# Scalar-engine schedule for copying the layer-0 modulation rows inside the mLSTM unit loop

A Trainium2 kernel in raw Bass, reviewed for correctness before it was run.

## The reference

~~~python
import math
import jax, jax.numpy as jnp
from jax import lax
import numpy as np
D_MODEL = 1024
BATCH = 1
SEQ = 512
DEPTH = 2
GRID_W = 64
CTX_LEN = 256
HEAD_DIM = 64
NA_HEADS = 4
NA_WIN_R = 8
NA_WIN_C = 16
ML_HEADS = 4
ML_CONV = 3
ML_CHUNK = 128
MLA_HEADS = 8
MLA_NOPE = 64
MLA_ROPE = 32
MLA_V = 64
Q_LORA = 384
KV_LORA = 256
NA_W = NA_HEADS * HEAD_DIM
ML_W = ML_HEADS * HEAD_DIM
MLA_W = MLA_HEADS * MLA_V
D_MIX = NA_W + ML_W + MLA_W
D_FF = -(-8 * D_MODEL // (3 * 256)) * 256
ROPE_BASE = 10000.0
EPS = 1e-6
Q_BLOCK = 128
NA_SCALE = HEAD_DIM ** -0.5
MLA_SCALE = (MLA_NOPE + MLA_ROPE) ** -0.5
IN_SPLITS = (NA_W, NA_W, NA_W, ML_W, ML_W, ML_W, ML_W, 4 * ML_HEADS, Q_LORA, KV_LORA, MLA_ROPE)
IN_OFFSETS = tuple(sum(IN_SPLITS[:i + 1]) for i in range(len(IN_SPLITS) - 1))
D_IN = sum(IN_SPLITS)
kernel_name = 'hybrid_na_mlstm_mla_dit_block'
def rms_norm(x, g):
    xf = x.astype(jnp.float32)
    y = xf * lax.rsqrt(jnp.mean(xf * xf, axis=-1, keepdims=True) + EPS)
    return (y * g).astype(x.dtype)
def modulation(cond, w_mod, b_mod):
    m = jax.nn.silu(cond) @ w_mod + b_mod
    return jnp.split(m, 6, axis=-1)
def modulate(x, g, shift, scale):
    return rms_norm(x, g) * (1.0 + scale[:, None, :]) + shift[:, None, :]
def swiglu(h, w_in, w_out):
    a, b = jnp.split(h @ w_in, 2, axis=-1)
    return (jax.nn.silu(a) * b) @ w_out
def flat_heads(a):
    return a.reshape(a.shape[0], a.shape[1], -1)
def axial_rope(n_tok, dim):
    n_freq = dim // 4
    inv = ROPE_BASE ** (-jnp.arange(n_freq, dtype=jnp.float32) / n_freq)
    t = jnp.arange(n_tok, dtype=jnp.int32)
    row = (t // GRID_W).astype(jnp.float32)
    col = (t % GRID_W).astype(jnp.float32)
    ang = jnp.concatenate([row[:, None] * inv, col[:, None] * inv], axis=-1)
    return jnp.cos(ang), jnp.sin(ang)
def apply_rope(x, cos, sin):
    half = x.shape[-1] // 2
    x1, x2 = x[..., :half], x[..., half:]
    cs = cos[:, None, :].astype(x.dtype)
    sn = sin[:, None, :].astype(x.dtype)
    return jnp.concatenate([x1 * cs - x2 * sn, x1 * sn + x2 * cs], axis=-1)
def attend(q, k, v, scale):
    s = jnp.einsum('bqhd,bkhd->bhqk', q, k).astype(jnp.float32) * scale
    p = jax.nn.softmax(s, axis=-1).astype(v.dtype)
    return jnp.einsum('bhqk,bkhd->bqhd', p, v)
def blocked_attention(q, k, v, scale):
    B, T, H, d = q.shape
    nb = T // Q_BLOCK
    qb = q.reshape(B, nb, Q_BLOCK, H, d).swapaxes(0, 1)
    ob = lax.map(lambda qi: attend(qi, k, v, scale), qb)
    return ob.swapaxes(0, 1).reshape(B, T, H, v.shape[-1])
def na_project(p, qk_gain):
    B, T, _ = p[0].shape
    q = rms_norm(p[0].reshape(B, T, NA_HEADS, HEAD_DIM), qk_gain[0])
    k = rms_norm(p[1].reshape(B, T, NA_HEADS, HEAD_DIM), qk_gain[1])
    v = p[2].reshape(B, T, NA_HEADS, HEAD_DIM)
    return q, k, v
def neighbourhood_attention(q, k, v, k_ctx, v_ctx, rpb):
    B, S, H, d = q.shape
    rows = S // GRID_W
    wr = min(NA_WIN_R, rows)
    qg, kg, vg = (a.reshape(B, rows, GRID_W, H, d) for a in (q, k, v))
    cols = np.arange(GRID_W)
    col_start = np.clip(cols - NA_WIN_C // 2, 0, GRID_W - NA_WIN_C)
    col_idx = col_start[:, None] + np.arange(NA_WIN_C)
    dc = col_idx - cols[:, None] + (NA_WIN_C - 1)
    n_loc = wr * NA_WIN_C
    def row_block(r):
        rs = jnp.clip(r - NA_WIN_R // 2, 0, rows - wr)
        q_r = lax.dynamic_index_in_dim(qg, r, axis=1, keepdims=False)
        k_w = lax.dynamic_slice_in_dim(kg, rs, wr, axis=1)[:, :, col_idx]
        v_w = lax.dynamic_slice_in_dim(vg, rs, wr, axis=1)[:, :, col_idx]
        dr = rs - r + jnp.arange(wr) + (NA_WIN_R - 1)
        bias = rpb[:, dr][:, :, dc].transpose(0, 2, 1, 3)
        s_loc = jnp.einsum('bchd,brcjhd->bhcrj', q_r, k_w).astype(jnp.float32) * NA_SCALE + bias
        s_ctx = jnp.einsum('bchd,bkhd->bhck', q_r, k_ctx).astype(jnp.float32) * NA_SCALE
        s = jnp.concatenate([s_loc.reshape(B, H, GRID_W, n_loc), s_ctx], axis=-1)
        p = jax.nn.softmax(s, axis=-1).astype(v.dtype)
        p_loc = p[..., :n_loc].reshape(B, H, GRID_W, wr, NA_WIN_C)
        p_ctx = p[..., n_loc:]
        return (jnp.einsum('bhcrj,brcjhd->bchd', p_loc, v_w)
                + jnp.einsum('bhck,bkhd->bchd', p_ctx, v_ctx))
    out = lax.map(row_block, jnp.arange(rows, dtype=jnp.int32))
    return out.swapaxes(0, 1).reshape(B, S, H, d)
def short_conv(x, w, b):
    K = w.shape[0]
    T = x.shape[1]
    xp = jnp.pad(x, ((0, 0), (K // 2, K - 1 - K // 2), (0, 0)))
    y = b + xp[:, 0:T] * w[0]
    for j in range(1, K):
        y = y + xp[:, j:j + T] * w[j]
    return jax.nn.silu(y)
def to_heads(a, H):
    B, T, _ = a.shape
    return a.reshape(B, T, H, -1).transpose(0, 2, 1, 3)
def mlstm_project(p, conv_w, conv_b, gate_b):
    qk = short_conv(jnp.concatenate([p[3], p[4]], axis=-1), conv_w, conv_b)
    q, k = jnp.split(qk, 2, axis=-1)
    q = to_heads(q, ML_HEADS).astype(jnp.float32)
    k = to_heads(k, ML_HEADS).astype(jnp.float32) * (HEAD_DIM ** -0.5)
    v = to_heads(p[5], ML_HEADS).astype(jnp.float32)
    gates = (p[7] + gate_b).astype(jnp.float32)
    return q, k, v, gates
def mlstm_chunkwise(q, k, v, log_i, log_f, state):
    B, H, T, d = q.shape
    L = ML_CHUNK
    nc = T // L
    def to_chunks(a):
        return jnp.moveaxis(a.reshape(B, H, nc, L, *a.shape[3:]), 2, 0)
    xs = (to_chunks(q), to_chunks(k), to_chunks(v), to_chunks(log_i), to_chunks(log_f))
    causal = np.tril(np.ones((L, L), dtype=bool))
    def step(carry, inp):
        C, n, m = carry
        qi, ki, vi, li, lf = inp
        b = jnp.cumsum(lf, axis=-1)
        g = b + m[..., None]
        D = jnp.where(causal, b[..., :, None] - b[..., None, :] + li[..., None, :], -jnp.inf)
        m_t = jnp.maximum(g, jnp.max(D, axis=-1))
        w_inter = jnp.exp(g - m_t)
        qk = jnp.einsum('bhtd,bhsd->bhts', qi, ki) * jnp.exp(D - m_t[..., None])
        num = (w_inter[..., None] * jnp.einsum('bhvk,bhtk->bhtv', C, qi)
               + jnp.einsum('bhts,bhsv->bhtv', qk, vi))
        den = w_inter * jnp.einsum('bhk,bhtk->bht', n, qi) + jnp.sum(qk, axis=-1)
        h = num / jnp.maximum(jnp.abs(den), jnp.exp(-m_t))[..., None]
        bL = b[..., -1]
        a = bL[..., None] - b + li
        m_new = jnp.maximum(bL + m, jnp.max(a, axis=-1))
        decay = jnp.exp(bL + m - m_new)
        wk = jnp.exp(a - m_new[..., None])
        C_new = decay[..., None, None] * C + jnp.einsum('bhs,bhsv,bhsk->bhvk', wk, vi, ki)
        n_new = decay[..., None] * n + jnp.einsum('bhs,bhsk->bhk', wk, ki)
        return (C_new, n_new, m_new), h
    state, hc = lax.scan(step, state, xs)
    return jnp.moveaxis(hc, 0, 2).reshape(B, H, T, d), state
def mlstm_bidir(q, k, v, gates, state_f, state_b):
    i_f, f_f, i_b, f_b = (g.transpose(0, 2, 1) for g in jnp.split(gates, 4, axis=-1))
    h_f, st_f = mlstm_chunkwise(q, k, v, i_f, jax.nn.log_sigmoid(f_f), state_f)
    flip = lambda a: jnp.flip(a, axis=2)
    h_b, st_b = mlstm_chunkwise(flip(q), flip(k), flip(v), flip(i_b), flip(jax.nn.log_sigmoid(f_b)), state_b)
    return h_f + flip(h_b), st_f, st_b
def mlstm_output(h, o, head_gain):
    B, H, T, d = h.shape
    hn = rms_norm(h.transpose(0, 2, 1, 3), head_gain)
    out = hn * jax.nn.sigmoid(o.reshape(B, T, H, d).astype(jnp.float32))
    return out.reshape(B, T, H * d).astype(o.dtype)
def mla_project(p, gq, gkv, w_uq, w_ukv, qk_gain, rope):
    B, T, _ = p[8].shape
    q = (rms_norm(p[8], gq) @ w_uq).reshape(B, T, MLA_HEADS, MLA_NOPE + MLA_ROPE)
    kv = (rms_norm(p[9], gkv) @ w_ukv).reshape(B, T, MLA_HEADS, MLA_NOPE + MLA_V)
    k_nope, v = kv[..., :MLA_NOPE], kv[..., MLA_NOPE:]
    k_rope = jnp.broadcast_to(p[10][:, :, None, :], (B, T, MLA_HEADS, MLA_ROPE))
    q = rms_norm(q, qk_gain[0])
    k = rms_norm(jnp.concatenate([k_nope, k_rope], axis=-1), qk_gain[1])
    if rope is not None:
        cos, sin = rope
        q = jnp.concatenate([q[..., :MLA_NOPE], apply_rope(q[..., MLA_NOPE:], cos, sin)], axis=-1)
        k = jnp.concatenate([k[..., :MLA_NOPE], apply_rope(k[..., MLA_NOPE:], cos, sin)], axis=-1)
    return q, k, v
def setup_inputs(seed: int = 0) -> dict:
    key = jax.random.key(seed)
    ks = jax.random.split(key, 24)
    D = D_MODEL
    def nrm(k, shape, s):
        return jax.random.normal(k, shape, jnp.float32) * s
    lin = jnp.linspace(3.0, 6.0, ML_HEADS, dtype=jnp.float32)
    zer = jnp.zeros((ML_HEADS,), jnp.float32)
    gate_base = jnp.concatenate([zer, lin, zer, lin])[None, :]
    return {
        'x': nrm(ks[0], (BATCH, SEQ, D), 1.0),
        'c': nrm(ks[1], (BATCH, D), 1.0),
        'ctx': nrm(ks[2], (BATCH, CTX_LEN, D), 1.0),
        'c_ctx': nrm(ks[3], (D,), 1.0),
        'w_mod': nrm(ks[4], (DEPTH, D, 6 * D), 0.5 * D ** -0.5),
        'b_mod': nrm(ks[5], (DEPTH, 6 * D), 0.02),
        'g_mix': 1.0 + nrm(ks[6], (DEPTH, D), 0.05),
        'g_ffn': 1.0 + nrm(ks[7], (DEPTH, D), 0.05),
        'w_in': nrm(ks[8], (DEPTH, D, D_IN), D ** -0.5),
        'b_gate': gate_base + nrm(ks[9], (DEPTH, 4 * ML_HEADS), 0.1),
        'na_qk_gain': 1.0 + nrm(ks[10], (DEPTH, 2, HEAD_DIM), 0.05),
        'na_rpb': nrm(ks[11], (DEPTH, NA_HEADS, 2 * NA_WIN_R - 1, 2 * NA_WIN_C - 1), 0.2),
        'ml_conv_w': nrm(ks[12], (DEPTH, ML_CONV, 2 * ML_W), ML_CONV ** -0.5),
        'ml_conv_b': nrm(ks[13], (DEPTH, 2 * ML_W), 0.02),
        'ml_head_gain': 1.0 + nrm(ks[14], (DEPTH, ML_HEADS, HEAD_DIM), 0.05),
        'mla_gq': 1.0 + nrm(ks[15], (DEPTH, Q_LORA), 0.05),
        'mla_gkv': 1.0 + nrm(ks[16], (DEPTH, KV_LORA), 0.05),
        'w_uq': nrm(ks[17], (DEPTH, Q_LORA, MLA_HEADS * (MLA_NOPE + MLA_ROPE)), Q_LORA ** -0.5),
        'w_ukv': nrm(ks[18], (DEPTH, KV_LORA, MLA_HEADS * (MLA_NOPE + MLA_V)), KV_LORA ** -0.5),
        'mla_qk_gain': 1.0 + nrm(ks[19], (DEPTH, 2, MLA_NOPE + MLA_ROPE), 0.05),
        'w_out': nrm(ks[20], (DEPTH, D_MIX, D), D_MIX ** -0.5),
        'w_ffn_in': nrm(ks[21], (DEPTH, D, 2 * D_FF), D ** -0.5),
        'w_ffn_out': nrm(ks[22], (DEPTH, D_FF, D), D_FF ** -0.5),
    }
def reference(x, c, ctx, c_ctx, w_mod, b_mod, g_mix, g_ffn, w_in, b_gate, na_qk_gain, na_rpb,
              ml_conv_w, ml_conv_b, ml_head_gain, mla_gq, mla_gkv, w_uq, w_ukv, mla_qk_gain,
              w_out, w_ffn_in, w_ffn_out):
    B, S, _ = x.shape
    rope = axial_rope(S, MLA_ROPE)
    zero_state = (jnp.zeros((B, ML_HEADS, HEAD_DIM, HEAD_DIM), jnp.float32),
                  jnp.zeros((B, ML_HEADS, HEAD_DIM), jnp.float32),
                  jnp.zeros((B, ML_HEADS), jnp.float32))
    xl, xc = x, ctx
    for l in range(DEPTH):
        need_ctx = l < DEPTH - 1
        sh1, sc1, gt1, sh2, sc2, gt2 = modulation(c, w_mod[l], b_mod[l])
        csh1, csc1, cgt1, csh2, csc2, cgt2 = modulation(c_ctx[None, :], w_mod[l], b_mod[l])
        pl = jnp.split(modulate(xl, g_mix[l], sh1, sc1) @ w_in[l], IN_OFFSETS, axis=-1)
        pc = jnp.split(modulate(xc, g_mix[l], csh1, csc1) @ w_in[l], IN_OFFSETS, axis=-1)
        qa_l, ka_l, va_l = na_project(pl, na_qk_gain[l])
        qa_c, ka_c, va_c = na_project(pc, na_qk_gain[l])
        oa_l = neighbourhood_attention(qa_l, ka_l, va_l, ka_c, va_c, na_rpb[l])
        qb_c, kb_c, vb_c, gb_c = mlstm_project(pc, ml_conv_w[l], ml_conv_b[l], b_gate[l])
        qb_l, kb_l, vb_l, gb_l = mlstm_project(pl, ml_conv_w[l], ml_conv_b[l], b_gate[l])
        hb_c, st_f, st_b = mlstm_bidir(qb_c, kb_c, vb_c, gb_c, zero_state, zero_state)
        hb_l, _, _ = mlstm_bidir(qb_l, kb_l, vb_l, gb_l, st_f, st_b)
        ob_l = mlstm_output(hb_l, pl[6], ml_head_gain[l])
        qc_l, kc_l, vc_l = mla_project(pl, mla_gq[l], mla_gkv[l], w_uq[l], w_ukv[l], mla_qk_gain[l], rope)
        qc_c, kc_c, vc_c = mla_project(pc, mla_gq[l], mla_gkv[l], w_uq[l], w_ukv[l], mla_qk_gain[l], None)
        oc_l = blocked_attention(qc_l, jnp.concatenate([kc_l, kc_c], axis=1),
                                 jnp.concatenate([vc_l, vc_c], axis=1), MLA_SCALE)
        mix_l = jnp.concatenate([flat_heads(oa_l), ob_l, flat_heads(oc_l)], axis=-1) @ w_out[l]
        xl = xl + gt1[:, None, :] * mix_l
        xl = xl + gt2[:, None, :] * swiglu(modulate(xl, g_ffn[l], sh2, sc2), w_ffn_in[l], w_ffn_out[l])
        if need_ctx:
            oa_c = attend(qa_c, ka_c, va_c, NA_SCALE)
            ob_c = mlstm_output(hb_c, pc[6], ml_head_gain[l])
            oc_c = attend(qc_c, kc_c, vc_c, MLA_SCALE)
            mix_c = jnp.concatenate([flat_heads(oa_c), ob_c, flat_heads(oc_c)], axis=-1) @ w_out[l]
            xc = xc + cgt1[:, None, :] * mix_c
            xc = xc + cgt2[:, None, :] * swiglu(modulate(xc, g_ffn[l], csh2, csc2), w_ffn_in[l], w_ffn_out[l])
    return xl
_drawn_inputs = setup_inputs
def setup_inputs(seed=0):
    import zlib
    import numpy as np
    out = dict(_drawn_inputs(seed))
    spreads = {}
    factors = {'g_mix': 6.633,
     'na_qk_gain': 8.0,
     'na_rpb': 8.0,
     'ml_conv_b': 36.826,
     'ml_head_gain': 8.0,
     'mla_gq': 8.0,
     'mla_gkv': 8.0,
     'mla_qk_gain': 8.0}
    for name, (base, spread) in spreads.items():
        noise = np.random.default_rng([zlib.crc32(name.encode()), seed]).standard_normal(out[name].shape)
        drawn = base * np.exp(spread * noise) if base else spread * noise
        out[name] = __import__('jax').numpy.asarray(drawn.astype(out[name].dtype))
    for name, factor in factors.items():
        out[name] = (out[name] * factor).astype(out[name].dtype)
    return out
~~~

## The kernel before

This version deadlocked:

~~~text
DeadlockException: Deadlock detected!
simulate(): machine quiescent with 17 timeline(s) still parked — deadlock:
  core 0 I-1204: parked on SemWait { wait: SyncWait { sync_type: semaphore, id: 132, ant_name: Some("mod_halves"), wait_mode: sem_ge_imm, wait_value: Some(48), wait_reg: None }, receive_overhead_ns: 4 }
  core 0 I-16600: parked on SemWait { wait: SyncWait { sync_type: semaphore, id: 168, ant_name: Some("ml_scalar"), wait_mode: sem_ge_imm, wait_value: Some(26), wait_reg: None }, receive_overhead_ns: 7 }
  core 0 I-16601: parked on DeviceAcquire { device: Engine { engine: DVE, component: WAIT_STAGE }, role: OTHER, parts: DeviceParts { mask: 65535, mode: 0 } }
  core 0 I-16603: parked on DeviceAcquire { device: Engine { engine: DVE, component: WAIT_STAGE }, role: OTHER, parts: DeviceParts { mask: 65535, mode: 0 } }
  core 0 I-16604: parked on DeviceAcquire { device: Engine { engine: DVE, component: WAIT_STAGE }, role: OTHER, parts: DeviceParts { mask: 65535, mode: 0 } }
  core 0 I-16606: parked on DeviceAcquire { device: Engine { engine: DVE, component: WAIT_STAGE }, role: OTHER, parts: DeviceParts { mask: 65535, mode: 0 } }
  core 0 I-16608: parked on DeviceAcquire { device: Engine { engine: DVE, component: WAIT_STAGE }, role: OTHER, parts: DeviceParts { mask: 65535, mode: 0 } }
  core 0 I-16610: parked on DeviceAcquire { device: Engine { engine: DVE, component: WAIT_STAGE }, role: OTHER, parts: DeviceParts { mask: 65535, mode: 0 } }
[cut]
~~~

Parts that the change does not touch are left out, as marked.

~~~python
import concourse.bass as bass
from concourse import mybir
from contextlib import ExitStack
import numpy as np
D_MODEL, SEQ, CTX_LEN, DEPTH = 1024, 512, 256, 2
TOK = CTX_LEN + SEQ
GRID_W, HEAD_DIM = 64, 64
NA_HEADS, NA_WIN_R, NA_WIN_C = 4, 8, 16
ML_HEADS, ML_CHUNK = 4, 128
MLA_HEADS, NOPE, ROPE, V_DIM = 8, 64, 32, 64
QK_DIM = NOPE + ROPE
Q_LORA, KV_LORA = 384, 256
D_FF = -(-8 * D_MODEL // (3 * 256)) * 256
GRID_R = SEQ // GRID_W
EPS, ROPE_BASE = 1e-6, 10000.0
P = 128
KT = D_MODEL // P
TT = TOK // P
CT = CTX_LEN // P
NG = 4 * ML_HEADS
NDR = 2 * NA_WIN_R - 1
NDC = 2 * NA_WIN_C - 1
NEG = -1.0e30
UW = 1024
NA_V, NA_QK, NA_OUT = 0, 2, 6
ML_G, ML_QK, ML_O, ML_V, ML_QK1 = 8, 9, 11, 13, 15
MA_CKV, MA_CQ, MA_KR, ML_OUT, MA_V, MA_HEAD, MA_OUT = 17, 19, 22, 23, 25, 26, 30
FF0 = 34
FF_GROUPS = (8, 8, 6)
assert sum(FF_GROUPS) * P == D_FF
FF_IN, FF_OUT = [], []
# ... lines 32 to 36 left out
UNITS = _u
RAW = 4
MODU = 12
MODC = 2 * MODU
MOD_HEAD = 8
MOD_GATE = 12
RING = 3
RING_AT = 20832
C_GMIX, C_GFFN, C_BMOD = 0, 8, 16
C_NAQ, C_NAK = 64, 66
C_GI, C_GF, C_GM = 67, 68, 69
C_CONV = 70
C_HG = 86
C_CQ, C_CKV = 88, 91
C_MQ, C_MK = 93, 94
NCOL = 95
# ... lines 53 to 56 left out
def build(nc, x_t, c_t, w_mod, w_stream, cols, rpb, c_f32, c_rope, c_gate, c_dir, out):
    fp32, fp32r, bf16 = mybir.dt.float32, mybir.dt.float32r, mybir.dt.bfloat16
    ALU, ACT, AX = mybir.AluOpType, mybir.ActivationFunctionType, mybir.AxisListType
    es = ExitStack()
    with es:
        def sb(name, shape, dt=fp32, stack=es):
            return stack.enter_context(nc.sbuf_tensor(name, shape, dt))
        def sem(name):
            return es.enter_context(nc.semaphore(name))
# ... lines 66 to 88 left out
        psum = es.enter_context(nc.psum_tensor("psum", [P, 8 * 512], fp32))
# ... lines 90 to 145 left out
        RNG, NRM, NA, ML, MA, FF = (scope(f) for f in (ring_scope, norm_scope, na_scope, ml_scope, ma_scope, ff_scope))
# ... lines 147 to 158 left out
        act_chain, dve_chain = sem("act_chain"), sem("dve_chain")
        mod_c, mod_row, mod_tr, mod_add = (sem(x) for x in ("mod_halves", "mod_rows", "mod_turned", "mod_added"))
        sq_done, sq_used, st_done = sem("sq_done"), sem("sq_used"), sem("st_done")
        r_done, t_done, h_hi, h_lo = sem("r_done"), sem("t_done"), sem("h_hi"), sem("h_lo")
# ... lines 163 to 180 left out
        HG = D_FF // P
# ... lines 182 to 190 left out
        XPL = 8 * (3 + len(FF_GROUPS))
# ... lines 192 to 216 left out
        PLAN = att_plan()
        NAJ = {(l, pr, j): 4 * l + 2 * pr + j for l in range(DEPTH) for pr in range(2) for j in range(2)}
        SMALLS = {(k, l): 16 * (2 * l + n) for l in range(DEPTH) for k, n in (("na", 1), ("ml", 2))}
        CHUNKS = (list(range(TT)), list(range(CT))[::-1] + list(range(CT, TT))[::-1])
# ... lines 221 to 225 left out
        MLU = 2 * ML_HEADS
        MOD_ML = MOD_GATE + 8
# ... lines 228 to 232 left out
        MAQ = [f"q{j}" for j in range(3)]
        MAJ = ["k0", "k1"] + MAQ
        T_ = counts(lambda full: ml_each(
# ... lines 236 to 240 left out
        A_ = counts(lambda full: ml_each(
# ... lines 242 to 246 left out
        D_ = counts(lambda full: ml_each(
# ... lines 248 to 298 left out
        RINGS = ring_order()
        RING_BANKS = (0, 1, 2, 6)
        K_PS = psum[:, 512 * 4 + 256:512 * 6]
        Q_PS = psum[:, 512 * 3:512 * 3 + TOK]
        AV_BANK = 7
        XQ, CQ = slice(0, SEQ), slice(SEQ, TOK)
# ... lines 305 to 315 left out
        def _(sp):
# ... lines 317 to 350 left out
            for n in range(MOD_GATE, MODC):
                for h in range(2 * n, 2 * n + 2):
                    load_mod(0, h)
                if n < MOD_ML:
                    load(ML_G + RAW + n - MOD_GATE)
            loads(ML_G + RAW + MOD_ML - MOD_GATE, FF0 + 4)
            sp.wait_ge(pe_phase, 8)
            for j in range(HG):
# ... lines 359 to 388 left out
        def _(act):
            A = nc.scalar.activation
# ... lines 391 to 393 left out
                ins.then_inc(act_chain, 1)
                act.wait_ge(act_chain, chain[0])
            def hi(u, q, first=False):
                if isinstance(u, int):
                    act.wait_ge(raw_full[q % RAW], 16 * (u // RAW + 1))
                if not first:
                    act.wait_ge(w_used, u - 1)
                A(whi[:, q % 2, :], raw[:, q % RAW, :], ACT.Copy).then_inc(hi_done, 1)
            def his(upto):
                while hi_next[0] < min(upto, DEPTH * UNITS):
                    hi(hi_next[0], hi_next[0], first=hi_next[0] < 2)
                    hi_next[0] += 1
            def barrier(next_unit):
                his(next_unit + 2)
                nph[0] += 1
                act.drain().then_inc(act_phase, 1)
                act.wait_ge(pe_phase, nph[0])
                act.wait_ge(dve_phase, nph[0])
            def rsqrt_of(dst, src, scale):
                n = dst.shape[0]
                seq(A(dst, src, ACT.Ln, bias=eps[0:n, 0:1], scale=scale))
                return A(dst, dst, ACT.Exp, scale=-0.5)
            def exp_ln_table():
                nc.scalar.preload_act_table_set("natural_log_exp_and_others")
            def small(dst, src):
                smalls[0] += 16
                act.dma_start(dst, src).then_inc(small_in, 16)
            def mod_row_of(l, n, src):
                e = l * MODC + n
                act.wait_ge(mod_c, 2 * (e + 1))
                if e >= 2:
                    act.wait_ge(mod_tr, e - 1)
                A(mrow[:, 256 * (e % 2):256 * (e % 2) + 256], src, ACT.Copy).then_inc(mod_row, 1)
            def norm_phase(l, which, full):
                exp_ln_table()
                n0 = 16 * l + 8 * which
                q0 = 0 if full else CTX_LEN
                for k in range(KT):
                    if l == 0 and which == 0:
                        act.wait_ge(xin[k], 16)
                    if which:
                        his(u0(l, MA_OUT) + k // 2 + 3)
                        act.wait_ge(x_free, 2 + l * XPL + 2 * KT + k + 1)
                    if k >= 2:
                        act.wait_ge(sq_used, n0 + k - 1)
                    A(NRM["sq"][:, k % 2, q0:], xres[:, k, q0:], ACT.Square).then_inc(sq_done, 1)
                act.wait_ge(st_done, 2 * l + which + 1)
                rsqrt_of(NRM["r"][:, q0:], psum_pair(psum, 3)[:, q0:], 1.0 / D_MODEL).then_inc(r_done, 1)
                if l == 0 and which == 0:
                    for n in range(MOD_HEAD):
                        mod_row_of(0, n, bank(n % 4)[:, 0:256])
                        if n == 3:
                            his(2)
                for k in range(KT):
                    act.wait_ge(t_done, n0 + k + 1)
                    rr = ranges(full)
                    for r0, r1 in rr:
                        ins = A(hhi[:, k, r0:r1], NRM["t"][:, k % 2, r0:r1], ACT.Identity,
                                bias=mods[:, l, 24 * which + k, cls(r0):cls(r0) + 1])
                    ins.then_inc(h_hi, 1)
            def na_inputs(l):
                small(NA["rb"][:, :], rpb[l])
                act.wait_ge(w_used, u0(l, NA_V) + 2)
                for b in range(3):
                    A(NA["vhi"][:, 2 * b:2 * b + 2, :], v_banks(psum, b),
                      ACT.Copy).then_inc(ev_a, 1)
                if l == 0:
                    for n in range(MOD_HEAD, MOD_GATE):
                        mod_row_of(0, n, bank(4)[:, 0:256])
            def na_pair(l, pr, full):
                for j in (0, 1):
                    u = u0(l, NA_QK) + 2 * pr + j
                    act.wait_ge(w_used, u + 1)
                    his(u + 3)
                    n = NAJ[l, pr, j]
                    if j:
                        act.wait_ge(ev_ps, n)
                    q0 = 0 if full or j else CTX_LEN
                    A(NA["sq"][:, q0:], psum_pair(psum, 2 + j)[:, q0:], ACT.Square).then_inc(sq2, 1)
                    act.wait_ge(ev_ps, n + 1)
                    if j:
                        act.wait_ge(ev_d, n)
                    rsqrt_of(NA["r"][:, q0:], psum_pair(psum, j)[:, q0:], 1.0 / HEAD_DIM).then_inc(rs2, 1)
            def att_act(S, l, kind, heads, scale):
                steps = [st for h in heads for st in PLAN[l, kind, h]]
                def exp_of(s, b, blk, qt, nk):
                    act.wait_ge(s_nmx, s + 1)
                    if s >= 2:
                        act.wait_ge(t_ps, s - 1)
                        act.wait_ge(s_rs, s - 1)
                    sc = psum_pair(psum, s % 2)
                    st = stat[:, s % 2, :]
                    pb = S["p"][:, s % 2, :]
                    if kind == "na" and blk:
                        A(pb[:, 0:CTX_LEN], sc[:, 0:CTX_LEN], ACT.Exp, bias=st[:, 2:3], accum_out=st[:, 4:5])
                        A(pb[:, CTX_LEN:], S["s2"][:, s % 2, :], ACT.Exp, bias=st[:, 2:3],
                          accum_out=st[:, 5:6]).then_inc(s_exp, 1)
                    else:
                        A(pb[:, 0:nk * P], sc[:, 0:nk * P], ACT.Exp, bias=st[:, 2:3], scale=scale,
                          accum_out=st[:, 4:5]).then_inc(s_exp, 1)
                def hi_of(s, b, blk, qt, nk):
                    act.wait_ge(t_ps, s + 1)
                    if b >= 2:
                        act.wait_ge(pv_ps, b - 1)
                    A(S["pthi"][:, b % 2, 0:nk, P * qt:P * qt + P],
                      psum_pair(psum, 2)[:, 0:nk * P].rearrange("p (k q) -> p k q", q=P),
                      ACT.Copy).then_inc(pt_hi, 1)
                for n, st in enumerate(steps):
                    if n:
                        hi_of(*steps[n - 1])
                    exp_of(*st)
                hi_of(*steps[-1])
            def ml_act(l, full):
                rows, tm, e, va, kt = ML["rows"], ML["tm"], ML["e"], ML["va"], ML["kt"]
                q0 = 0 if full else CTX_LEN
                small(ML["mask"][:, :], c_gate)
                his(u0(l, ML_G) + 3)
                act.wait_ge(ml_d, D_(l, "gates"))
                seq(A(rows[:, 2, :], rows[:, 1, :], ACT.Abs))
                seq(A(rows[:, 2, :], rows[:, 2, :], ACT.Exp, scale=-1.0))
                A(rows[:, 2, :], rows[:, 2, :], ACT.Ln, bias=1.0).then_inc(ml_a, 1)
                def mod_rows(upto):
                    while l == 0 and nmod[0] < upto:
                        n = nmod[0]
                        mod_row_of(0, n, bank(5)[:, 0:256])
                        nmod[0] += 1
                nmod = [MOD_GATE]
                mod_rows(MOD_GATE + 1)
                his(u0(l, ML_QK) + 3)
                act.wait_ge(ml_d, D_(l, "cv0"))
                A(ML["qk0"][:, 0, :], ML["qk0"][:, 0, :], ACT.Silu).then_inc(ml_a, 1)
                mod_rows(MOD_GATE + 2)
                his(u0(l, ML_QK) + 4)
                act.wait_ge(ml_d, D_(l, "ck0"))
                A(ML["qk0"][:, 1, :], ML["qk0"][:, 1, :], ACT.Silu).then_inc(ml_a, 1)
                mod_rows(MOD_GATE + 3)
                for i in range(2):
                    u = u0(l, ML_O) + i
                    act.wait_ge(w_used, u + 1)
                    A(ML["osig"][:, i, q0:], psum_pair(psum, i)[:, q0:], ACT.Sigmoid).then_inc(ml_a, 1)
                    his(u + 3)
                    mod_rows(MOD_GATE + 4 + i)
                exp_ln_table()
                def v_of(i):
                    act.wait_ge(ml_t, T_(l, f"v{i}"))
                    A(va[:, 2 * i:2 * i + 2, :, 0:64],
                      bank((6, 7, 4)[i]).rearrange("p (t h d) -> p t h d", t=2, h=4), ACT.Copy).then_inc(ml_a, 1)
                def keys_of(pr, name, banks):
                    act.wait_ge(ml_t, T_(l, name))
                    A(kt[:, 0:4, P * pr:P * pr + P], banks[0].rearrange("p (t n) -> p t n", t=4), ACT.Copy, scale=HEAD_DIM ** -0.5)
                    A(kt[:, 4:6, P * pr:P * pr + P], banks[1][:, 0:256].rearrange("p (t n) -> p t n", t=2), ACT.Copy,
                      scale=HEAD_DIM ** -0.5).then_inc(ml_a, 1)
                v_of(0)
                mod_rows(MOD_GATE + 6)
                v_of(1)
                mod_rows(MOD_GATE + 7)
                act.wait_ge(ml_d, D_(l, "rows"))
                A(ML["small"][:, 3, :], ML["small"][:, 2, :], ACT.Exp).then_inc(ml_a, 1)
                keys_of(0, "kt0", (bank(2), bank(3)))
                act.wait_ge(ml_t, T_(l, "tm"))
                for g in range(2):
                    v = bank(g)[:, 0:432].rearrange("p (c q r) -> p c q r", c=3, q=4)
                    A(tm[:, 3 * g:3 * g + 3, 0, :], v[:, :, 0, :], ACT.Copy)
                    ins = A(tm[:, 3 * g:3 * g + 3, 1:4, :], v[:, :, 1:4, :], ACT.Exp)
                ins.then_inc(ml_a, 1)
                mod_rows(MOD_GATE + 8)
                v_of(2)
                his(u0(l, ML_V) + 4)
                act.wait_ge(ml_t, T_(l, "dec"))
                A(ML["dec"][:, :, :], bank(0)[:, 0:24].rearrange("p (x c) -> p x c", x=4), ACT.Copy).then_inc(ml_a, 1)
                def weights(i):
                    h, cs = ml_unit(l, i)
                    for d in range(2):
                        act.wait_ge(ml_t, T_(l, f"e{'ab'[d]}{i}"))
                        if d == 0 and i >= 2:
                            act.wait_ge(ml_t, T_(l, f"i{i - 2}"))
                        for n, c in enumerate(cs):
                            ins = A(e[:, i % 2, d, P * n:P * n + P], bank(2 + d)[:, P * n:P * n + P], ACT.Exp,
                                    bias=tm[:, c, 0, 32 * d + h:32 * d + h + 1])
                        ins.then_inc(ml_a, 1)
                def square(h):
                    act.wait_ge(ml_d, D_(l, f"hs{h}"))
                    if h:
                        act.wait_ge(ml_d, D_(l, f"ss{h - 1}"))
                    c0 = 0 if full else CT
                    A(ML["sq"][:, c0:, :], ML["hsum"][:, h % 2, c0:, :], ACT.Square).then_inc(ml_a, 1)
                def root(h):
                    act.wait_ge(ml_d, D_(l, f"ss{h}"))
                    c0 = 0 if full else CT
                    rsqrt_of(ML["ssq"][:, c0:], ML["ssq"][:, c0:], 1.0 / HEAD_DIM).then_inc(ml_a, 1)
                def keep(j):
                    u = u0(l, MA_CKV) + j
                    act.wait_ge(w_used, u + 1)
                    src, _, _, p0 = latent_input(j, full)
                    A(src[:, p0:], psum_pair(psum, 3 if j < 4 else 1)[:, p0:], ACT.Copy).then_inc(ml_a, 1)
                    his(u + 3)
                weights(0)
                for i in range(MLU):
                    if i < MLU - 1:
                        weights(i + 1)
                    if i < 4:
                        mod_rows(MOD_ML + i + 1)
                    if i in (2, 4, 6):
                        square(i // 2 - 1)
                    if i == 2:
                        his(u0(l, ML_QK1) + 4)
                        act.wait_ge(ml_d, D_(l, "cq1"))
                        A(ML["qk1"][:, 0, :], ML["qk1"][:, 0, :], ACT.Silu).then_inc(ml_a, 1)
                        act.wait_ge(ml_d, D_(l, "ck1"))
                        A(ML["qk1"][:, 1, :], ML["qk1"][:, 1, :], ACT.Silu).then_inc(ml_a, 1)
                        exp_ln_table()
                    if i == 3:
                        keys_of(1, "kt1", (bank(6), bank(7)))
                    if i in (3, 5, 7):
                        root((i - 3) // 2)
                    if i == 6:
                        A(MA["sqk"][:, :], ML["raw"][:, 0, :], ACT.Square).then_inc(ml_a, 1)
                        A(MA["sqq"][:, :], ML["raw"][:, 1, :], ACT.Square).then_inc(ml_a, 1)
                    if i >= 4:
                        keep(i - 4)
                square(3)
                root(3)
                keep(4)
                for j, x in enumerate(("sqk", "sqq")):
                    act.wait_ge(ml_t, T_(l, "nk"))
                    A(MA[x][:, q0:], ML["raw"][:, 2 + j, q0:], ACT.Square).then_inc(ml_a, 1)
                rsqrt_of(MA["r"][:, 1, :], psum_pair(psum, 3), 1.0 / KV_LORA).then_inc(ml_a, 1)
                u = u0(l, MA_KR)
                act.wait_ge(w_used, u + 1)
                A(ML["raw2"][64:128, 1, :], psum_pair(psum, 0)[64:128, :], ACT.Copy).then_inc(ml_a, 1)
                his(u + 4)
                act.wait_ge(ml_t, T_(l, "nq0"))
                A(MA["sqk"][:, q0:], ML["raw2"][:, 0, q0:], ACT.Square).then_inc(ml_a, 1)
                act.wait_ge(ml_t, T_(l, "nq2"))
                rsqrt_of(MA["r"][:, 0, q0:], psum_pair(psum, 1)[:, q0:], 1.0 / Q_LORA).then_inc(ml_a, 1)
                act.wait_ge(ml_a, A_(l, "raw_kr"))
                A(MA["sqk"][64:96, :], ML["raw2"][64:96, 1, :], ACT.Square).then_inc(ml_a, 1)
                for j, name in enumerate(MAJ):
                    act.wait_ge(ml_d, D_(l, f"t_{name}"))
                    src, hi_, _, p0 = latent_input(j, full)
                    A(hi_[:, p0:], src[:, p0:], ACT.Copy).then_inc(ml_a, 1)
            def latent_act(l, full):
                n, scale = lat_steps(l), QK_DIM ** -0.5
                G = lambda h: MLA_HEADS * l + h
                qw = TOK if full else SEQ
                rk, rq = MA["r"][:, 0, :], MA["r"][:, 1, :]
                def filled(*name):
                    at = RINGS[(l,) + name]
                    act.wait_ge(bank_full[at % 4], at // 4 + 1)
                    return bank(RING_BANKS[at % 4]), at % 4
                def probs(h, i):
                    s = lat_step(l, h, i)
                    src, b = filled("st", h, i)
                    if s >= 2:
                        act.wait_ge(p_lo, s - 1)
                    A(MA["p"][:, s % 2, :], src, ACT.Exp, scale=scale).then_inc(bank_free[b], 1)
                def v_hi(t):
                    src, b = filled("v", t)
                    v = src.rearrange("p (j a n) -> p j a n", j=MLA_HEADS // 2, a=2)
                    A(v_heads(hhi, t, 0), v[:, :, 0, :], ACT.Copy)
                    A(v_heads(hhi, t, 1), v[:, :, 1, :], ACT.Copy).then_inc(ma_v, 1)
                def k_square(h):
                    act.wait_ge(k_proj, G(h) + 1)
                    A(MA["sqk"][0:64, :], K_PS[0:64, :], ACT.Square).then_inc(k_sq, 1)
                def q_square(h):
                    act.wait_ge(q_proj, G(h) + 1)
                    A(MA["sqq"][0:96, 0:qw], Q_PS[0:96, 0:qw], ACT.Square).then_inc(q_sq, 1)
                def k_rsqrt(h):
                    if G(h):
                        act.wait_ge(k_lo, G(h))
                    for x, (c0, c1) in enumerate(((CTX_LEN, TOK), (0, CTX_LEN))):
                        src, b = filled("sumk", h, x)
                        A(rk[:, c0:c1], src[:, 0:c1 - c0], ACT.Ln, bias=eps[:, 0:1], scale=1.0 / QK_DIM).then_inc(bank_free[b], 1)
                    act.wait_ge(bank_free[b], RINGS[l, "sumk", h, 1] // 4 + 1)
                    A(rk, rk, ACT.Exp, scale=-0.5).then_inc(k_r, 1)
                def q_rsqrt(h):
                    if G(h):
                        act.wait_ge(q_lo, G(h))
                    for x, cs in enumerate((XQ, CQ) if full else (XQ,)):
                        src, b = filled("sumq", h, x)
                        A(rq[:, cs], src[:, 0:cs.stop - cs.start], ACT.Ln, bias=eps[:, 0:1],
                          scale=1.0 / QK_DIM).then_inc(bank_free[b], 1)
                    act.wait_ge(bank_free[b], RINGS[l, "sumq", h, 1 if full else 0] // 4 + 1)
                    A(rq[:, 0:qw], rq[:, 0:qw], ACT.Exp, scale=-0.5).then_inc(q_r, 1)
                def k_round(h):
                    act.wait_ge(k_t, G(h) + 1)
                    A(MA["khi"][0:96, h % 2, :], rk[0:96, :], ACT.Copy).then_inc(k_hi, 1)
                def q_round(h):
                    act.wait_ge(q_t, G(h) + 1)
                    A(MA["qhi"][0:96, h % 2, 0:qw], rq[0:96, 0:qw], ACT.Copy).then_inc(q_hi, 1)
                def row(h, x):
                    src, b = filled("row", h, x)
                    cs = (XQ, CQ)[x]
                    A(MA["qhi"][96:97, h % 2, cs], src[96:97, 0:cs.stop - cs.start], ACT.Copy, scale=-1.0).then_inc(bank_free[b], 1)
                def inverse(h, x):
                    ro, rs = o_rows(h)
                    cs = (XQ, CQ)[x]
                    if x == 0:
                        act.wait_ge(av_x, lat_x(l, h, TT - 1))
                        src = bank(AV_BANK)
                    else:
                        src, b = filled("avc", h)
                    m = o_count(l, h, x)
                    if m:
                        act.wait_ge(o_mul, m)
                    seq(A(MA["rec"][ro, cs], src[rs, 0:cs.stop - cs.start], ACT.Ln))
                    A(MA["rec"][ro, cs], MA["rec"][ro, cs], ACT.Exp, scale=-1.0).then_inc(o_rec, 1)
                def o_round(h, x):
                    ro, rs = o_rows(h)
                    cs, ts = (XQ, CQ)[x], (slice(CTX_LEN, TOK), slice(0, CTX_LEN))[x]
                    act.wait_ge(o_mul, o_count(l, h, x) + 1)
                    A(hhi[ro, h // 2, ts], MA["of"][ro, cs], ACT.Copy).then_inc(o_hi, 1)
                for h in range(-2, MLA_HEADS + 1):
                    now, nxt, nxt2, was = (0 <= x < MLA_HEADS for x in (h, h + 1, h + 2, h - 1))
                    if nxt2 and h % 2 == 0 and h >= 0:
                        his(u0(l, MA_HEAD) + (h + 2) // 2 + 2)
                    if h == MLA_HEADS - 2:
                        his(u0(l, MA_OUT) + 2)
                    for i in range(n):
                        if now:
                            probs(h, i)
                        if h == -2 and i < TT:
                            v_hi(i)
                            if i == TT - 1:
                                his(u0(l, MA_HEAD) + 2)
                        if i == 0 and nxt:
                            q_rsqrt(h + 1)
                            k_round(h + 1)
                        if i == 2:
                            if nxt:
                                q_round(h + 1)
                            if was:
                                inverse(h - 1, 0)
                                if full:
                                    inverse(h - 1, 1)
                        if i == 3:
                            if nxt2:
                                k_square(h + 2)
                            if was:
                                o_round(h - 1, 0)
                        if i == 4:
                            if nxt2:
                                q_square(h + 2)
                            if was and full:
                                o_round(h - 1, 1)
                        if i == 5 and nxt2:
                            k_rsqrt(h + 2)
                        if i == n - 1 and nxt:
                            row(h + 1, 0)
                            if full:
                                row(h + 1, 1)
            def ff_act(l, full):
                q0 = 0 if full else CTX_LEN
                j0 = 0
                for g, n in enumerate(FF_GROUPS):
                    b = u0(l, FF_IN[g])
                    his(b + 4)
                    for j in range(j0, j0 + n):
                        par, u = j % 2, b + 2 * (j - j0)
                        act.wait_ge(w_used, u + 2)
                        act.wait_ge(ff_free, l * HG + j + 1)
                        A(FF["sa"][:, par, q0:], ff_psum(par, 0, full), ACT.Silu).then_inc(ff_sa, 1)
                        if l == 0:
                            mod_row_of(1, MODN(j), bank(6)[:, 0:256])
                        his(min(u + 6, b + 2 * n + 2))
                    his(u0(l, FF_OUT[g]) + 4)
                    if l == 0 and g < len(FF_GROUPS) - 1:
                        mod_row_of(1, MODN(j0 + n) - 1, bank(6)[:, 0:256])
                    his(u0(l, FF_OUT[g]) + KT + (2 if g < len(FF_GROUPS) - 1 else 0))
                    j0 += n
            act.wait_ge(cin_in, 16)
            act.wait_ge(csil_zero, 1)
            seq(A(csil[:, :, 0:2], cin[:, :, :], ACT.Silu))
            for l in range(DEPTH):
                full = l < DEPTH - 1
                norm_phase(l, 0, True)
                na_inputs(l)
                barrier(u0(l, NA_QK))
                for pr in range(2):
                    na_pair(l, pr, full)
                    barrier(u0(l, NA_QK) + 2 * pr + 2)
                    att_act(NA, l, "na", (2 * pr, 2 * pr + 1), 1.0)
                    barrier(u0(l, NA_QK) + 2 * pr + 2)
                his(u0(l, ML_G))
                barrier(u0(l, ML_G))
                ml_act(l, full)
                barrier(u0(l, MA_V))
                latent_act(l, full)
                barrier(u0(l, MA_OUT))
                norm_phase(l, 1, full)
                his(u0(l, FF0) + 2)
                ff_act(l, full)
                barrier(u0(l + 1, 0))
        @block.tensor
        def _(pe):
            mm = nc.tensor.matmul
            nph, nfill = [0], [0]
            def barrier():
                nph[0] += 1
                pe.drain().then_inc(pe_phase, 1)
                pe.wait_ge(act_phase, nph[0])
                pe.wait_ge(dve_phase, nph[0])
# ... lines 796 to 912 left out
            def att_pe(S, l, kind, heads, qk_of, vt):
# ... lines 914 to 946 left out
                N = len(steps)
# ... lines 948 to 1149 left out
            def latent_pe(l, full):
                n = lat_steps(l)
                G = lambda h: MLA_HEADS * l + h
# ... lines 1153 to 1368 left out
        def _(dve):
            V = nc.vector
# ... lines 1371 to 1482 left out
            def att_dve(S, l, kind, heads, scale, dst):
# ... lines 1484 to 1523 left out
                N = len(steps)
# ... lines 1525 to 1739 left out
            def latent_dve(l, full):
                n = lat_steps(l)
                G = lambda h: MLA_HEADS * l + h
# ... lines 1743 to 2000 left out
def tables():
# ... lines 2002 to 2012 left out
    f[:, 3 * P + 256:3 * P + 320] = np.tile(np.where(inside, 0.0, NEG), (2, 1))
# ... lines 2014 to 2052 left out
def kernel(**inputs):
# ... lines 2054 to 2057 left out
    aps = [nc.dram_tensor(k, v.shape, mybir.dt.from_np(v.dtype), kind="ExternalInput").ap() for k, v in arrays.items()]
    aps.append(nc.dram_tensor("out", (P, KT, SEQ), mybir.dt.float32, kind="ExternalOutput").ap())
# ... lines 2060 to 2064 left out
~~~

## The change

The layer-0 modulation vector is built in 24 rows of 256 columns, and the last four rows are produced while the mLSTM unit loop runs. The scalar engine copies each row out of PSUM bank 5 so that the tensor engine can turn it and the vector engine can add the bias. The edit moves those four copies from trips 0 to 3 to trips 1 to 4. Each row is then taken one unit later, and the second pair's key copy (`kt1`) no longer waits behind row 23.

~~~diff
--- before.py
+++ after.py
@@ -590,10 +590,10 @@
                 weights(0)
                 for i in range(MLU):
                     if i < MLU - 1:
                         weights(i + 1)
-                    if i < 4:
-                        mod_rows(MOD_ML + i + 1)
+                    if 1 <= i <= 4:
+                        mod_rows(MOD_ML + i)
                     if i in (2, 4, 6):
                         square(i // 2 - 1)
                     if i == 2:
                         his(u0(l, ML_QK1) + 4)
~~~

## The check

The check is the build for the chip, then a run in the instruction-level simulator with its race detector on. The run must end, and the outputs must be finite and agree with the reference within bounds. The ways it can end:

A. it passes
B. a data race: two accesses to the same memory (SBUF, PSUM or DRAM) that nothing orders, a PSUM bank conflict among them
C. a semaphore race: a wait that different increments can meet, or an increment or clear that is not ordered with a wait and can change what the wait sees
D. deadlock or hang: instructions wait on each other for ever, whether the build finds the cycle, the simulator stops, or the run times out
E. NaN or inf turns up in an output or on the way
F. wrong values: finite, but they differ from the reference by more than the check allows
G. a read of memory that was never written or still holds another tile's data, or an access out of bounds
H. the build refuses the kernel: no space, an operand or instruction that the hardware rules do not allow, or a check of the builder such as low-precision accumulation
I. the chip stops the program with an error

## The review, before the run

**What the old report says.** ScalarE was parked on `mod_halves >= 48`. In `mod_row_of` the wait is `2 * (e + 1)`, so e = 23: the last layer-0 row, copied in old trip 3.

VectorE was parked on `ml_scalar >= 26`. Counting `ml_a` in layer 0:
- The section before the loop gives 12, and `weights(0)` brings it to 14.
- Trips 0 and 1 bring it to 18.
- Trip 2 adds `weights(3)`, `square(0)` and two Silu, reaching 23.
- In trip 3, `weights(4)` reaches 25, and `keys_of(1, "kt1", ...)` is number 26.

VectorE therefore needed `kt1`, which stood behind row 23 on ScalarE. TensorE had not produced row 23's halves. The likely reason is that it first waits for VectorE work that lies behind `kt1`. That closes the cycle.

**Counts after the edit.** `mod_rows(upto)` copies while `nmod < upto`. The part before the loop ends at `mod_rows(MOD_GATE + 8)`, so `nmod` = 20. Trips 1, 2, 3 and 4 call it with 21, 22, 23 and 24. They copy rows 20, 21, 22 and 23, one each, and the total stays 24. Layer 1 is unaffected because of `while l == 0`. No `ml_a` increment moves, so the `A_` counts still hold.

**Old cycle.** Trip 3 now waits only for `mod_halves >= 46`, which the old run had already met. `kt1` follows in the same trip, VectorE gets its 26, and TensorE can reach row 23. ScalarE asks for 48 only in trip 4, after `weights(5)`.

**New cycles through later copies.** TensorE must wait for the copy of row n-1 before it writes row n into `bank(5)[:, 0:256]`.
- The old run passed `weights(4)` before it stalled, so row 23's product lies after `eb4` in TensorE's stream.
- If rows 20 to 22 follow the same pattern, row 20+i is produced after `e(i+1)`.
- The copy of row 19+i now comes in trip i after `weights(i+1)`. That needs only `ea`/`eb` of unit i+1 and, from unit 2 on, `i{i-1}`, all earlier in TensorE's stream.
- Row 22's copy now also sits behind trip 2's `square(0)` and the two Silu. The old run got through these without row 23.

**Row buffer.** `mrow` has two slots. The wait `act.wait_ge(mod_tr, e - 1)` requires row e-2 to have been turned. For row 23 that is row 21, which can be turned together with the product of row 22.

**Least trusted place.** TensorE's turn of each row is not shown. If it turned row 20+i straight after producing it, or at the head of trip i+1 before `e(i+2)`, it would wait for a copy that ScalarE makes only after `weights(i+2)`. That would be a fresh deadlock. Two `mrow` slots and the e-2 wait suggest that the turn trails by one row, which is safe.

**Loads.** SP loads mod rows 20 to 23 after unit 19 and before unit 20. `hi(20)` is first asked for by `keep(1)` in trip 5, after row 23's copy. `keep(0)` calls `his(20)`, which stops at unit 19. No cycle appears here.

**PSUM.** ScalarE now holds bank 5 one trip longer. In the visible ML code it reads banks 0 to 3, 4, 6 and 7 for other work, and bank 5 only for mod rows. The Trainium skill's PSUM page makes the hazard bank by quadrant, so an unshown TensorE use of bank 5 in trip 4 that no wait orders with ScalarE's row copy could collide. None is visible.

**Memory and numerics.** `MA["sqk"]` and `MA["sqq"]` are first written in trip 6. That is after ScalarE has waited for all 48 halves, so any overlap with the mod ring stays ordered. Values, shapes and dtypes do not change. Copy needs no special activation table.

**After the loop.** The old run never got past this point. The FF phase's `mod_row_of(1, ...)` makes 22 + 2 = 24 copies, which matches `MODC`, but its TensorE side is unseen.

Chances: A 63%, B 6%, C 3%, D 18%, E 1%, F 6%, G 1%, H 1%, I 1%.

Forecast: A

## The result

The version failed with a data race.

~~~text
RaceCondition: Single-core race (core 0)
READ(maraw) without proper synchronization with prior op WRITE(maraw) which is Activation instruction #224, but this READ is only synchronized with Activation instructions through #222.
Prior Instruction I-1244 : ACT Activation wait:S[w_used]>=19 out=[dt.float32@maraw_set+768:[[3072, 128], [1, 768]]] in=[dt.float32@psum_set+3328:[[4096, 128], [1, 768]], 0, 1, 0] func=ActivationFunctionType.Copy  update:S[ml_scalar]++1
Current Instruction I-1261 : ACT Activation out=[dt.float32@masqq_set:[[768, 128], [1, 768]]] in=[dt.float32@maraw_set+768:[[3072, 128], [1, 768]], 0, 1, 0] func=ActivationFunctionType.Square  update:S[ml_scalar]++1
~~~

## The repair

A later version passed the same check. Against the failing version:

~~~diff
--- before.py
+++ after.py
@@ -601,34 +601,37 @@
                         A(ML["qk1"][:, 0, :], ML["qk1"][:, 0, :], ACT.Silu).then_inc(ml_a, 1)
                         act.wait_ge(ml_d, D_(l, "ck1"))
                         A(ML["qk1"][:, 1, :], ML["qk1"][:, 1, :], ACT.Silu).then_inc(ml_a, 1)
                         exp_ln_table()
                     if i == 3:
                         keys_of(1, "kt1", (bank(6), bank(7)))
                     if i in (3, 5, 7):
                         root((i - 3) // 2)
                     if i == 6:
+                        act.wait_ge(ml_a, A_(l, "raw_k1"))
                         A(MA["sqk"][:, :], ML["raw"][:, 0, :], ACT.Square).then_inc(ml_a, 1)
                         A(MA["sqq"][:, :], ML["raw"][:, 1, :], ACT.Square).then_inc(ml_a, 1)
                     if i >= 4:
                         keep(i - 4)
                 square(3)
                 root(3)
                 keep(4)
                 for j, x in enumerate(("sqk", "sqq")):
                     act.wait_ge(ml_t, T_(l, "nk"))
+                    act.wait_ge(ml_a, A_(l, "raw_q1"))
                     A(MA[x][:, q0:], ML["raw"][:, 2 + j, q0:], ACT.Square).then_inc(ml_a, 1)
                 rsqrt_of(MA["r"][:, 1, :], psum_pair(psum, 3), 1.0 / KV_LORA).then_inc(ml_a, 1)
                 u = u0(l, MA_KR)
                 act.wait_ge(w_used, u + 1)
                 A(ML["raw2"][64:128, 1, :], psum_pair(psum, 0)[64:128, :], ACT.Copy).then_inc(ml_a, 1)
-                his(u + 4)
+                his(u + 3)
                 act.wait_ge(ml_t, T_(l, "nq0"))
+                act.wait_ge(ml_a, A_(l, "raw_q2"))
                 A(MA["sqk"][:, q0:], ML["raw2"][:, 0, q0:], ACT.Square).then_inc(ml_a, 1)
                 act.wait_ge(ml_t, T_(l, "nq2"))
                 rsqrt_of(MA["r"][:, 0, q0:], psum_pair(psum, 1)[:, q0:], 1.0 / Q_LORA).then_inc(ml_a, 1)
                 act.wait_ge(ml_a, A_(l, "raw_kr"))
                 A(MA["sqk"][64:96, :], ML["raw2"][64:96, 1, :], ACT.Square).then_inc(ml_a, 1)
                 for j, name in enumerate(MAJ):
                     act.wait_ge(ml_d, D_(l, f"t_{name}"))
                     src, hi_, _, p0 = latent_input(j, full)
                     A(hi_[:, p0:], src[:, p0:], ACT.Copy).then_inc(ml_a, 1)
~~~

## Which parts matter

Each of these was run through the same check:

- only the part of the repair at lines 610 to 610 (from `A(MA["sqk"][:, :], ML["raw"][:, 0, :], ACT.Square).then_inc(ml_a, 1)`) of the failing version: deadlocked ("DeadlockException: Deadlock detected! / simulate(): machine quiescent with 35 timeline(s) still parked — deadlock: /   core 0 I-1303: parked on SemWait { wait: SyncWait { sync_type: semaphore, id: 126, ant_name: Some("w_used"), wait_mode: sem_ge_imm, wait_value: Some(24), wait_reg: None }, receive_overhead_ns: 8 }")
- only the part of the repair at lines 619 to 619 (from `A(MA[x][:, q0:], ML["raw"][:, 2 + j, q0:], ACT.Square).then_inc(ml_a, `) of the failing version: failed with a data race, as before
- only the part of the repair at lines 624 to 626 (from `his(u + 4)`) of the failing version: failed with a data race, as before
- the repair without its part at lines 610 to 610 (from `A(MA["sqk"][:, :], ML["raw"][:, 0, :], ACT.Square).then_inc(ml_a, 1)`) of the failing version: failed with a data race, as before
- the repair without its part at lines 619 to 619 (from `A(MA[x][:, q0:], ML["raw"][:, 2 + j, q0:], ACT.Square).then_inc(ml_a, `) of the failing version: passed the check
- the repair without its part at lines 624 to 626 (from `his(u + 4)`) of the failing version: deadlocked ("DeadlockException: Deadlock detected! / simulate(): machine quiescent with 35 timeline(s) still parked — deadlock: /   core 0 I-1305: parked on SemWait { wait: SyncWait { sync_type: semaphore, id: 126, ant_name: Some("w_used"), wait_mode: sem_ge_imm, wait_value: Some(24), wait_reg: None }, receive_overhead_ns: 8 }")

## Why

**The two accesses.** The prior instruction is a ScalarE Copy with `wait:S[w_used]>=19` and output `maraw_set+768`, which is the second 768-column slot of `ML["raw"]`. It is `keep(1)`: `u = u0(l, MA_CKV) + j` gives 17 + 1 = 18, and `act.wait_ge(w_used, u + 1)` gives 19. `keep(i - 4)` makes it trip 5 in layer 0.

The current instruction is `A(MA["sqq"][:, :], ML["raw"][:, 1, :], ACT.Square)` in trip 6. It reads that slot, and no ScalarE wait before the read covers the Copy's completion. Both instructions are on one engine, but program order alone does not count as an order between a write and a later read.

**Why the message says 222.** In trip 5 the two Activations directly before `keep(1)` are the Ln and Exp of `root(1)`. `rsqrt_of` wraps the Ln in `seq`, which waits on `act_chain`; the Exp is not waited for. If the checker numbers ScalarE instructions one by one, Ln is 222, Exp 223 and the Copy 224. That numbering is inferred, but it fits. It also explains why the `sqk` read just before was not reported: `keep(0)` ran in trip 4, before that Ln. The waits in `weights(7)` and `square(2)` evidently reach no further.

**What the change did.** It moved no line of this race. The earlier version stopped at row 23 in trip 3, before `keep` had run. Delaying the row copies let the run reach trip 6 and expose a race that was already there.

**What removes it.** The repair adds `act.wait_ge(ml_a, A_(l, "raw_k1"))` before the two squares. By code order, `keep(1)` brings `ml_a` to 35 in layer 0: 31 after trip 4, then two for `weights(6)` and one for `root(1)`. The table behind `A_` is left out, but the name fits. The wait makes the read follow the Copy's completion, so it cures the race. The runs agree: the repair without it races, and neither other part alone removes the race.

**A second fault behind the first.** With only that wait, the check deadlocks on `w_used >= 24`. Among the visible ScalarE waits this is `hi(25)`, from `act.wait_ge(w_used, u - 1)`. It is called by `his(u + 4)` after `u = u0(l, MA_KR)`, where u = 22 and the limit is 26.

In code order, `hi(25)` stands before the `raw2` square, the query rsqrt, the `raw_kr` square and the five `hi_` copies. It wants unit 23, the first `ML_OUT` unit, to have been used. TensorE or VectorE presumably needs some of that later ScalarE work before unit 23; their lines are left out.

`his(u + 3)` stops at `hi(24)`, which needs `w_used >= 23`, a value ScalarE has already waited for. Unit 25 is then converted at `barrier(u0(l, MA_V))`. Lines 624 to 626 also add the `raw_q2` wait, but an added wait cannot free a blocked one, so `his(u + 3)` clears the deadlock.

**What is not needed.** The repair without the `raw_q1` wait passed. The likely reason is that `root(3)` waits for its Ln, which comes after `keep(2)` and `keep(3)`. By the same reasoning the `raw_q2` wait looks redundant, since the rsqrt of `MA["r"][:, 1, :]` waits for a Ln after `keep(4)`. Dropping it alone was not run.

The smallest set shown to pass is line 610 together with lines 624 to 626. Which unshown instruction closes the second cycle is not settled.

## On a chip

Harm from this race is possible but not shown: the Trainium skill's VectorE page measures stale same-engine reads without a semaphore, mostly between consecutive VectorE instructions and in one ScalarE accumulator case, and says one intervening VectorE instruction removes them. Here `weights(7)`, `square(2)` and the `sqk` square stand between the write and the read, and no page measures this ScalarE pair, so a chip may well return the right data. The deadlock behind it is a circular semaphore wait and would be expected to hang a chip too; that rests on the simulator and the visible code.

## The review in hindsight

The review checked "`MA["sqk"]` and `MA["sqq"]` are first written in trip 6" and concluded that "any overlap with the mod ring stays ordered", which is a different question from this race. It looked only at the destinations of the two squares. The source of the second, `ML["raw"][:, 1, :]`, is written by `keep(1)` one trip earlier on the same engine. The review names neither that read nor a wait that covers the write.

The visible code showed the opposite habit. `act.wait_ge(ml_a, A_(l, "raw_kr"))` stands before the square of a slot that ScalarE itself had copied, and `seq` waits between a Ln and its Exp. The squares in trip 6 have neither.

The review also wrote "After the loop. The old run never got past this point", but the old run had stopped in trip 3. The rest of trip 3 after `weights(4)`, trips 4 to 7 and everything behind them in `ml_act` were therefore equally untested. Its stated doubts were TensorE's unseen row turns, an unshown use of bank 5 and the FF phase.

The account of the old deadlock holds: the run reached trip 6, so the wait for 48 was met. The cycle at `his(u + 4)` depends on lines left out and is no fair charge, though `hi(25)` demanding unit 23 ahead of later ScalarE work could have been flagged as a doubt.

## What to carry to other kernels

When a change clears a deadlock, treat every line after the old stopping point as new code and check it in full, inside the same loop first. For each read, find the last writer even when it is on the same engine, and find the semaphore wait or explicit drain that covers that write's completion; program order is not enough for the race detector. A wait on the completion of a later compute instruction of that engine can cover earlier writes, as the Ln's wait did here, so see whether one lies between the write and the read; an increment on a trailing nop, with no covering wait or drain before it, does not show that an earlier write has landed. One reported fault can hide the next, as the deadlock behind this race shows.
